# A change to a kernel

A Trainium2 kernel in raw Bass for eight cores. Each change is traced through the code before it is run; then its result is given, and at the end why.

## The inputs

From the reference program:

~~~python
D_MODEL = 1024
BATCH = 32
SEQ = 256
DEPTH = 2
DEC_BATCH = 8
DEC_SEQ = 1024
PAST_LEN = 256
GRID_W = 64
N_LRU_LAYERS = (DEPTH + 1) // 2
N_CM_LAYERS = DEPTH // 2
LRU_WIDTH = D_MODEL
LRU_HEADS = 16
LRU_HEAD_DIM = LRU_WIDTH // LRU_HEADS
CONV_WIDTH = 4
LRU_C = 8.0
CHUNK = 128
CM_WIDTH = D_MODEL
CM_GROUPS = 8
CM_GROUP_DIM = CM_WIDTH // CM_GROUPS
D_FF = int(math.ceil(8 * D_MODEL / 3 / 256) * 256)
N_MOD = 6
EPS = 1e-6
kernel_name = "hybrid_rglru_chunkmlp_diffusion_step"
def setup_inputs(seed: int = 0) -> dict:
    key = jax.random.key(seed)
    ks = iter(jax.random.split(key, 40))
    def nrm(shape, scale):
        return jax.random.normal(next(ks), shape, jnp.float32) * scale
    def gain(shape):
        return 1.0 + nrm(shape, 0.05)
    D, W, F = D_MODEL, LRU_WIDTH, D_FF
    u = jax.random.uniform(next(ks), (N_LRU_LAYERS, 2, W), jnp.float32, 0.9, 0.999)
    s = u ** (1.0 / LRU_C)
    lam = jnp.log(s) - jnp.log1p(-s)
    return {
        "x_prompt": nrm((BATCH, SEQ, D), 1.0),
        "x_sample": nrm((DEC_BATCH, DEC_SEQ, D), 1.0),
        "state_lru": nrm((DEC_BATCH, N_LRU_LAYERS, 2, W), 1.0),
        "c": nrm((DEC_BATCH, D), 1.0),
        "c_ctx": nrm((D,), 1.0),
        "mod_w": nrm((DEPTH, D, N_MOD * D), 0.5 * D ** -0.5),
        "mod_b": nrm((DEPTH, N_MOD * D), 0.02),
        "norm_mix": gain((DEPTH, D)),
        "norm_ffn": gain((DEPTH, D)),
        "lru_w_in": nrm((N_LRU_LAYERS, D, 2 * W), D ** -0.5),
        "lru_conv_w": nrm((N_LRU_LAYERS, CONV_WIDTH, W), CONV_WIDTH ** -0.5),
        "lru_conv_b": nrm((N_LRU_LAYERS, W), 0.02),
        "lru_ga_w": nrm((N_LRU_LAYERS, 2, LRU_HEADS, LRU_HEAD_DIM, LRU_HEAD_DIM), LRU_HEAD_DIM ** -0.5),
        "lru_ga_b": nrm((N_LRU_LAYERS, 2, W), 0.02),
        "lru_gx_w": nrm((N_LRU_LAYERS, 2, LRU_HEADS, LRU_HEAD_DIM, LRU_HEAD_DIM), LRU_HEAD_DIM ** -0.5),
        "lru_gx_b": nrm((N_LRU_LAYERS, 2, W), 0.02),
        "lru_lambda": lam,
        "lru_w_out": nrm((N_LRU_LAYERS, W, D), W ** -0.5),
        "cm_w_in": nrm((N_CM_LAYERS, D, 2 * CM_WIDTH), D ** -0.5),
        "cm_b_in": nrm((N_CM_LAYERS, 2 * CM_WIDTH), 0.02),
        "cm_ln_g": gain((N_CM_LAYERS, CM_WIDTH)),
        "cm_ln_b": nrm((N_CM_LAYERS, CM_WIDTH), 0.02),
        "cm_w_s": nrm((N_CM_LAYERS, CM_GROUPS, CHUNK, CHUNK), CHUNK ** -0.5),
        "cm_b_s": gain((N_CM_LAYERS, CM_GROUPS, CHUNK)),
        "cm_w_out": nrm((N_CM_LAYERS, CM_WIDTH, D), CM_WIDTH ** -0.5),
        "ffn_w_gate": nrm((DEPTH, D, F), D ** -0.5),
        "ffn_w_up": nrm((DEPTH, D, F), D ** -0.5),
        "ffn_w_down": nrm((DEPTH, F, D), F ** -0.5),
        "final_norm": gain((D,)),
    }
~~~

## The kernel

This version passes the check below. Parts that the changes do not touch are left out, as marked.

~~~python
import numpy as np
import concourse.bass as bass
import concourse.mybir as mybir
from concourse.bass_utils import run_bass_kernel_spmd
from contextlib import ExitStack
F32 = mybir.dt.float32
BF16 = mybir.dt.bfloat16
AF = mybir.ActivationFunctionType
ALU = mybir.AluOpType
NCORES = 8
D = 1024
KC = 8
T = 2048
TT = 512
HT = 1024
FF = 2816
# ... lines 17 to 24 left out
def R_GAB(z, c=0): return 176 + z * 8 + c
def R_GXB(z, c=0): return 192 + z * 8 + c
def R_LAM(z, c=0): return 208 + z * 8 + c
def R_BINU(c=0): return 224 + c
def R_LNG(c=0): return 232 + c
# ... lines 30 to 36 stand in the diff
    def __init__(self):
        self.w = None
        self.r = []
class _H:
    def __init__(self, call):
        self.call = call
    def then_inc(self, sem, n):
        self.call.append((sem, n))
# ... lines 45 to 52 left out
    def activation(self, *a, **k):
        return self._rec("activation", a, k)
# ... lines 55 to 60 left out
    def dma_start(self, *a, **k):
        return self._rec("dma_start", a, k)
    def matmul(self, *a, **k):
        return self._rec("matmul", a, k)
# ... lines 65 to 68 left out
    def tensor_copy(self, *a, **k):
        return self._rec("tensor_copy", a, k)
# ... lines 71 to 76 left out
    def transpose(self, *a, **k):
        return self._rec("transpose", a, k)
# ... lines 79 to 108 left out
class Prog:
    def __init__(self):
        self.tasks = []
        self.prio = 1
    def _add(self, eng, fns, rd, wr, extra, dur, prio, func=None, nbytes=0, dsem=None):
# ... lines 114 to 116 left out
        t.dur, t.func, t.nbytes, t.dsem = dur, func, nbytes, dsem
# ... lines 118 to 140 left out
    def op(self, eng, fn, rd=(), wr=(), extra=(), dur=0.7, prio=None, func=None):
        return self._add(eng, [fn], rd, wr, extra, dur, prio, func)
    def group(self, fns, rd=(), wr=(), extra=(), n=512, prio=None, dur=None):
        if dur is None:
            dur = len(fns) * (n / 2.4 + 2.5) / 1000.0
        return self._add("pe", fns, rd, wr, extra, dur, prio)
    def dma(self, eng, dsem, fn, rd=(), wr=(), extra=(), nbytes=0, prio=None):
        return self._add(eng, [fn], rd, wr, extra, 0.9 if eng == "pool" else 0.1, prio, None, nbytes, dsem)
# ... lines 149 to 201 left out
        order.sort(key=lambda t: (t.start, t.seq))
        return order
    def emit(self, order, sems, dsems):
        q = {e: [] for e in ("pe", "act", "dve", "pool", "sp")}
        count = {e: 0 for e in q}
        dcount = {n: 0 for n in dsems}
        known = {e: {} for e in q}
        for t in order:
# ... lines 210 to 212 left out
            for d in t.deps:
                if e == "pe" and d.eng == "pe" and d.dsem is None:
                    continue
                key, val = d.tok
# ... lines 217 to 219 left out
            for key, (val, d) in items:
                if kn.get(key, 0) >= val:
                    continue
                sem = sems[key] if key in sems else dsems[key]
                q[e].append([["wait_ge", (sem, val), {}]])
# ... lines 225 to 229 left out
            if t.dsem is not None:
                dcount[t.dsem] += 16
                t.tok = (t.dsem, dcount[t.dsem])
                t.last.then_inc(dsems[t.dsem], 16)
# ... lines 234 to 240 left out
def snapshot(ress):
    out = set()
    for r in ress:
        if r.w is not None:
            out.add(r.w)
        out.update(r.r)
    return list(out)
class Ring:
    def __init__(self, P, slots):
        self.P, self.slots, self.k = P, slots, 0
    def load(self, fn, nbytes, prio=None):
        name, tile, res = self.slots[self.k % len(self.slots)]
# ... lines 253 to 256 left out
class Banks:
    def __init__(self, ids):
        self.ids, self.i = ids, 0
    def __call__(self):
        b = self.ids[self.i % len(self.ids)]
        self.i += 1
        return b
def emit_program(P, A):
    x_fm, h, FS, MS, reg = A["x_fm"], A["h"], A["FS"], A["MS"], A["reg"]
    rstd, tmpn, tff, pcol, dcol = A["rstd"], A["tmpn"], A["tff"], A["pcol"], A["dcol"]
    pb = A["pb"]
    banks = [pb[:, i, :] for i in range(8)]
    identF, onesB = A["identF"], A["onesB"]
    XR = {(m, tt): Res() for m in range(KC) for tt in range(4)}
    HR = {(m, tt): Res() for m in range(KC) for tt in range(4)}
    FSR = {(j, tl): Res() for j in range(8) for tl in range(2)}
    MSR = {(m, tl): Res() for m in range(KC) for tl in range(2)}
    BANK = [Res() for _ in range(8)]
    RSTD = [Res(), Res()]
    TMPN = [Res(), Res()]
    TFF = [Res() for _ in range(4)]
    CONST = Res()
# ... lines 279 to 281 left out
    ringM = Ring(P, slotsM)
    ringG = Ring(P, ringF.slots + [("rg%d" % i, MS[:, 2 * i:2 * i + 2, :].rearrange("p a b -> p (a b)"), Res()) for i in range(4)])
    ringP = Ring(P, slotsM + [("rt%d" % i, tff[:, i, :].bitcast(BF16), TFF[i]) for i in (1, 2, 3)])
    rot = {"n": 0, "t": 0, "s": 0}
    def nxt(key, n):
        i = rot[key] % n
        rot[key] += 1
        return i
    def tsl(tt):
        return slice(tt * TT, (tt + 1) * TT)
    def col(r, n=1):
        return pcol[:, r:r + n]
    P.prio = 0
    P.op("pool", lambda e: e.memset(identF[:], 0.0), wr=[CONST], dur=0.3)
    P.op("pool", lambda e: e.affine_select(out=identF[:], in_=identF[:], compare_op=ALU.not_equal, fill=1.0,
                                           base=0, pattern=[[-1, 128]], channel_multiplier=1), wr=[CONST], dur=0.3)
    P.op("pool", lambda e: e.memset(onesB[:], 1.0), wr=[CONST], dur=0.3)
    P.op("pool", lambda e: e.memset(A["mhalf"][:, 0:1], -0.5), wr=[CONST], dur=0.2)
    P.op("pool", lambda e: e.memset(A["mhalf"][:, 1:2], EPS), wr=[CONST], dur=0.2)
    P.op("pool", lambda e: e.memset(A["onesrowF"][:], 1.0), wr=[CONST], dur=0.2)
# ... lines 302 to 314 stand in the diff
    P.op("act", lambda e: e.activation(out=dcol[:, SPT:SPT + 16], in_=col(R_LAM(0), 16), func=AF.Exp, scale=-1.0),
         rd=[CONST], wr=[CONST], dur=0.3)
    P.op("act", lambda e: e.activation(out=dcol[:, SPT:SPT + 16], in_=dcol[:, SPT:SPT + 16], func=AF.Ln, bias=1.0),
         rd=[CONST], wr=[CONST], dur=0.3)
    P.op("dve", lambda e: e.tensor_scalar(out=dcol[:, NSP4:NSP4 + 16], in0=dcol[:, SPT:SPT + 16], scalar1=-4.0, scalar2=None,
                                          op0=ALU.mult), rd=[CONST], wr=[CONST], dur=0.2)
    P.op("dve", lambda e: e.tensor_scalar(out=dcol[:, HGA:HGA + 32], in0=col(R_GAB(0), 32), scalar1=0.5, scalar2=None,
                                          op0=ALU.mult), rd=[CONST], wr=[CONST], dur=0.2)
    P.op("dve", lambda e: e.tensor_scalar(out=dcol[:, H0X2:H0X2 + 16], in0=col(R_ST(0), 16), scalar1=2.0, scalar2=None,
                                          op0=ALU.mult), rd=[CONST], wr=[CONST], dur=0.2)
    P.prio = 1
    modT, amod = A["modT"], A["amod"]
    def mod_piece(l, G, kc, prio=None, ring=ringF):
        def desc(slot):
            return slot, A["d_modw"][l, kc * 128:(kc + 1) * 128, G * 2048:(G + 1) * 2048]
        wv, wres = ring.load(desc, 1 << 20, prio=prio)
# ... lines 331 to 336 stand in the diff
        ti = 0
        tv = tff[:, ti, :]
        P.op("dve", lambda e: e.tensor_copy(out=tv, in_=banks[7][:]), rd=[BANK[7]], wr=[TFF[ti]], prio=0)
        P.group([(lambda e, q=q: e.transpose(out=banks[7][:, q * 128:(q + 1) * 128], in_=tv[:, q * 128:(q + 1) * 128],
                                             identity=identF[:])) for q in range(4)], rd=[TFF[ti], CONST], wr=[BANK[7]], prio=0)
# ... lines 342 to 347 left out
        if G == 0:
            for g in range(2):
                P.op("dve", lambda e: e.scalar_tensor_tensor(out=amod[:, l, 0, :, g], in0=modT[:, l, 8:16, g], scalar=1.0,
                                                             in1=col(R_NMIX(l), 8), op0=ALU.add, op1=ALU.mult),
                     rd=[CONST], wr=[MODR[l][G]], dur=0.2, prio=0)
        if G == 2:
            for g in range(2):
                P.op("dve", lambda e: e.scalar_tensor_tensor(out=amod[:, l, 1, :, g], in0=modT[:, l, 32:40, g], scalar=1.0,
                                                             in1=col(R_NFFN(l), 8), op0=ALU.add, op1=ALU.mult),
# ... lines 357 to 385 stand in the diff
                 rd=[XR[(m, tt)] for m in range(2 * q, 2 * q + 2)], wr=[HR[(m, tt)] for m in range(2 * q, 2 * q + 2)], dur=1.04)
        b = gb()
        P.group([(lambda e, kc=kc: e.matmul(banks[b], lhsT=onesB[:], rhs=h[:, kc, tsl(tt)], start=(kc == 0),
                                            stop=(kc == KC - 1))) for kc in range(KC)],
                rd=[HR[(m, tt)] for m in range(KC)] + [CONST], wr=[BANK[b]])
        u = tt % 2
        P.op("act", lambda e: e.activation(out=rstd[:, u, :], in_=banks[b], func=AF.Ln, bias=epsc, scale=1.0 / D),
             rd=[BANK[b], CONST], wr=[RSTD[u]], func="ln")
        P.op("act", lambda e: e.activation(out=rstd[:, u, :], in_=rstd[:, u, :], func=AF.Exp, scale=-0.5), wr=[RSTD[u]], func="exp")
# ... lines 395 to 397 left out
    def norm_apply(l, kind, tt):
# ... lines 399 to 401 left out
        for kc in range(KC):
            ti = nxt("n", 2)
            tv = tmpn[:, ti, :]
            P.op("dve", lambda e: e.scalar_tensor_tensor(
                out=tv, in0=x_fm[:, kc, tsl(tt)], scalar=amod[:, l, kind, kc, g:g + 1], in1=rstd[:, u, :],
                op0=ALU.mult, op1=ALU.mult), rd=[XR[(kc, tt)], RSTD[u], MODR[l][G2]], wr=[TMPN[ti]], dur=0.75)
            P.op("act", lambda e: e.activation(
                out=h[:, kc, tsl(tt)], in_=tv, func=AF.Identity, bias=modT[:, l, jsh * 8 + kc, g:g + 1], scale=1.0),
                rd=[TMPN[ti], MODR[l][G1]], wr=[HR[(kc, tt)]], dur=0.72)
    def resid(l, jgate, m, tt, b, prio=None):
        g = tt // 2
        P.op("dve", lambda e: e.scalar_tensor_tensor(out=x_fm[:, m, tsl(tt)], in0=banks[b], scalar=modT[:, l, jgate * 8 + m, g:g + 1],
                                                     in1=x_fm[:, m, tsl(tt)], op0=ALU.mult, op1=ALU.add),
# ... lines 415 to 422 stand in the diff
        for m in range(KC):
            wv, wres = w128(key, m * 128)
            for tl in range(2):
                b = gb()
                P.group([(lambda e, kc=kc: e.matmul(banks[b], lhsT=wv[:, kc, :], rhs=MS[:, kc, tsl(tl)],
                                                    start=(kc == 0), stop=(kc == KC - 1))) for kc in range(KC)],
                        rd=[wres] + [MSR[(kc, tl)] for kc in range(KC)], wr=[BANK[b]])
                resid(l, 2, m, 2 * hf + tl, b)
    def out_proj_tl(l, key, hf, gb):
# ... lines 432 to 446 stand in the diff
    BF = Banks([0, 1, 2, 3])
    BM = Banks([4, 5, 6])
    def ffn(l, hf, extra=(), mods=(), after=None):
        mods = list(mods)
        first = [True]
        tts = (2 * hf, 2 * hf + 1)
        for (j0, j1) in FGROUPS:
            nj = j1 - j0
            for jp in range(j0, j1, 2):
# ... lines 456 to 463 stand in the diff
                    jj = jp + mm - j0
                    for tl, tt in enumerate(tts):
                        bs = []
                        for wv, wres in w:
                            b = BF()
                            bs.append(b)
                            P.group([(lambda e, kc=kc: e.matmul(banks[b], lhsT=wv[:, kc, mm * 128:(mm + 1) * 128],
                                                                rhs=h[:, kc, tsl(tt)], start=(kc == 0), stop=(kc == KC - 1)))
# ... lines 472 to 476 left out
                        P.op("dve", lambda e: e.scalar_tensor_tensor(out=tv, in0=tv, scalar=1.0, in1=banks[bs[0]],
                                                                     op0=ALU.add, op1=ALU.mult),
                             rd=[BANK[bs[0]]], wr=[TFF[ti]], dur=0.75, prio=1)
                        P.op("dve", lambda e: e.tensor_tensor(out=FS[:, jj, tsl(tl)], in0=tv, in1=banks[bs[1]], op=ALU.mult),
                             rd=[BANK[bs[1]], TFF[ti]], wr=[FSR[(jj, tl)]], extra=extra, dur=0.7, prio=1)
                if mods:
                    mod_piece(*mods.pop(0), prio=2)
            last = after is not None and j1 == 22
# ... lines 485 to 492 stand in the diff
                for mm in range(2):
                    for tl in tls:
                        b = BF()
                        P.group([(lambda e, jj=jj: e.matmul(banks[b], lhsT=wv[:, jj, mm * 128:(mm + 1) * 128],
                                                            rhs=FS[:, jj, tsl(tl)], start=(jj == 0), stop=(jj == nj - 1)))
                                 for jj in range(nj)], rd=[wres] + [FSR[(jj, tl)] for jj in range(nj)], wr=[BANK[b]], prio=5)
                        resid(l, 5, pi * 2 + mm, 2 * hf + tl, b, prio=1)
# ... lines 500 to 513 left out
    xcb = reg[:, o:o + 512].bitcast(BF16); o += 512
    T1 = [reg[:, o:o + 1024], reg[:, o + 1024:o + 2048]]; o += 2048
    T2 = [reg[:, o:o + 1024], reg[:, o + 1024:o + 2048]]; o += 2048
    T3 = [reg[:, o:o + 1024], reg[:, o + 1024:o + 2048]]; o += 2048
    dcv = reg[:, o:o + 512].bitcast(BF16).rearrange("p (u k n) -> p u k n", u=2, k=4); o += 512
    xc = reg[:, o:o + 1024]; o += 1024
# ... lines 520 to 537 left out
    class LRes:
        def __init__(self):
            self.xr, self.xc, self.xcb = Res(), Res(), Res()
            self.T1, self.T2, self.T3 = [Res(), Res()], [Res(), Res()], [Res(), Res()]
        def all(self):
            return [self.xr, self.xc, self.xcb] + self.T1 + self.T2 + self.T3
    LR = [LRes() for _ in range(3)]
    DCV, GWR = [Res(), Res()], [Res(), Res()]
# ... lines 546 to 552 stand in the diff
        else:
            sets = [(LSet(0, 1024), [LR[0], LR[1]])]
        for S, rs in sets:
            P.op("pool", lambda e: e.memset(S.xr, 0.0), wr=[r.xr for r in rs], extra=extra, dur=1.0)
        k = 0
        for c in range(KC):
            u = c % 2
            wx, wxres = w128("d_lru_w_in", c * 128, ring)
# ... lines 561 to 574 left out
            for un in ([0], [1]) if hf == 0 else ([0, 1],):
                S, rs = sets[k % len(sets)]
# ... lines 577 to 579 left out
                rxr, rxc, rxcb = [r.xr for r in rs], [r.xc for r in rs], [r.xcb for r in rs]
                r1, r2, r3 = ([[r.T1[z] for r in rs] for z in range(2)], [[r.T2[z] for r in rs] for z in range(2)],
# ... lines 582 to 594 left out
                for i, tl in enumerate(un):
                    b = gbf()
                    if hf == 0:
                        rk = lambda kk: xs3[:, :, kk:kk + 256]
                        ov = banks[b].rearrange("p (s w) -> p s w", w=256)
                    else:
                        rk = lambda kk: S.xr[:, i * TT + kk:i * TT + kk + TT]
                        ov = banks[b]
# ... lines 603 to 610 stand in the diff
                            b = gbg()
                            isl = slice(i * TT, (i + 1) * TT)
                            P.group([lambda e: e.matmul(banks[b], lhsT=gw[:, u, idx, :], rhs=S.xcb[:, isl], start=True, stop=True)],
# ... lines 614 to 624 stand in the diff
                for z in range(2):
                    P.op("act", lambda e: e.activation(out=S.T2[z], in_=S.T2[z], func=AF.Sqrt, bias=1.0, scale=-1.0),
                         wr=r2[z], dur=0.15 + 0.45 * w, func="sqrt")
                    P.op("dve", lambda e: e.tensor_tensor(out=S.T3[z], in0=S.T3[z], in1=S.T2[z], op=ALU.mult), rd=r2[z],
                         wr=r3[z], dur=0.1 + 0.56 * w)
                    if hf == 0:
                        a4 = S.T1[z].rearrange("p (s w) -> p s w", w=256)
                        P.op("dve", lambda e: e.memset(a4[:, :, 0 if z == 0 else 255], 0.0), wr=r1[z], dur=0.1)
# ... lines 633 to 637 left out
                    P.op("dve", lambda e: e.tensor_tensor_scan(out=dirn(S.T2[z]), data0=dirn(S.T1[z]), data1=dirn(S.T3[z]),
                                                               initial=ini, op0=ALU.mult, op1=ALU.add),
                         rd=r1[z] + r3[z] + [CONST], wr=r2[z], dur=0.1 + 1.12 * w)
                    if hf == 0:
                        h4 = S.T2[z].rearrange("p (s w) -> p s w", w=256)
                        P.op("pool", lambda e: e.tensor_scalar(out=stfm[:, c, 2 * un[0]:2 * un[0] + 2, z], in0=h4[:, :, 255 if z == 0 else 0],
# ... lines 644 to 668 stand in the diff
    VG, VTM = [[Res(), Res()], [Res(), Res()]], [Res(), Res()]
    CRES = WVR + [CCR, WSTR, BINR] + VG[0] + VG[1] + VTM
    cmx = {}
    def cm_setup(gb):
        ex = snapshot(LRES)
        cmx["ex"] = ex
        lnb_row = vg[0][0:1, :]
        bs_row = vg[1][0:1, :].rearrange("p (g n) -> p g n", n=128)
        rs_row = tmpn[0:1, :, :].rearrange("p a b -> p (a b)").rearrange("p (g n) -> p g n", n=128)
# ... lines 678 to 695 stand in the diff
                                              rhs=wsT[:, q * 4 + g, :], start=True, stop=True)) for g in range(4)],
                    rd=[WSTR, CONST], wr=[BANK[b]], n=128)
            P.op("dve", lambda e: e.tensor_copy(out=rs_row[:, q * 4:q * 4 + 4, :], in_=banks[b][0:1, :].rearrange("p (g n) -> p g n", n=128)),
                 rd=[BANK[b]], wr=TMPN)
        for q in range(2):
            b = gb()
            fns = []
# ... lines 703 to 713 left out
    def cm(hf, gb):
# ... lines 715 to 724 left out
        for j in range(8):
            u = j % 2
            tl = j // 4
            tt = 2 * hf + tl
            jsl = slice(hf * HT + j * 128, hf * HT + (j + 1) * 128)
            lsl = slice(j * 128, (j + 1) * 128)
            st = stats[:, u, :]
            for q in range(2):
                b = gb()
                fns = [(lambda e, kc=kc: e.matmul(banks[b], lhsT=h[:, kc, jsl], rhs=wvt[:, kc, q * 512:(q + 1) * 512],
# ... lines 735 to 741 stand in the diff
                     rd=[VG[u][q]], wr=[STAT[u]])
            P.op("dve", lambda e: e.bn_aggr(out=st[:, 12:14], in_=st[:, 0:12]), wr=[STAT[u]], dur=0.21)
            P.op("dve", lambda e: e.tensor_scalar(out=st[:, 14:15], in0=st[:, 13:14], scalar1=EPS, scalar2=None, op0=ALU.add),
                 wr=[STAT[u]], dur=0.16)
            P.op("pool", lambda e: e.tensor_tensor(out=st[:, 15:16], in0=st[:, 14:15], in1=A["mhalf"][:, 0:1], op=ALU.pow),
                 rd=[CONST], wr=[STAT[u]], dur=0.55)
            P.op("dve", lambda e: e.tensor_scalar(out=vtm[u], in0=vg[u], scalar1=st[:, 12:13], scalar2=st[:, 15:16],
                                                  op0=ALU.subtract, op1=ALU.mult), rd=[STAT[u]] + VG[u], wr=[VTM[u]], dur=0.81)
            for q in range(2):
                b = gb()
                P.group([(lambda e, g4=g4: e.matmul(banks[b][:, g4 * 128:(g4 + 1) * 128],
                                                    lhsT=vtm[u][:, (q * 4 + g4) * 128:(q * 4 + g4 + 1) * 128],
                                                    rhs=wsT[:, q * 4 + g4, :], start=True, stop=True))
                         for g4 in range(4)], rd=[VTM[u], WSTR], wr=[BANK[b]], n=160)
                tv = vg[u][:, q * 512:(q + 1) * 512].rearrange("p (g n) -> p g n", n=128)
                gfv = col(R_LNG(4 * q), 4).unsqueeze(2).to_broadcast([128, 4, 128])
                P.op("dve", lambda e: e.tensor_tensor(out=tv, in0=banks[b].rearrange("p (g n) -> p g n", n=128), in1=gfv, op=ALU.mult),
                     rd=[BANK[b], CONST], wr=[VG[u][q]])
            tv = vg[u].rearrange("p (g n) -> p g n", n=128)
            P.op("dve", lambda e: e.tensor_tensor(out=tv, in0=tv, in1=Cc[:], op=ALU.add), rd=[CCR], wr=VG[u], dur=1.22)
# ... lines 762 to 810 stand in the diff
            mod_piece(0, G, kc, prio=2)
    out_proj_tl(0, "d_lru_w_out", 0, BM)
    for tt in (0, 1):
# ... lines 814 to 824 stand in the diff
    cm_setup(BM)
    ffn(0, 0, extra=fsA, mods=[(1, 0, kc) for kc in range(KC)])
    ffn(0, 1, mods=[(1, G, kc) for G in (1, 2) for kc in range(KC)])
    for tt in (0, 1):
        norm_tile(1, 0, tt, BM)
    cm(0, BM)
    for tt in (0, 1):
        norm_tile(1, 1, tt, BM)
    for tt in (2, 3):
        norm_tile(1, 0, tt, BM)
    cm(1, BM)
    for tt in (2, 3):
# ... lines 837 to 848 stand in the diff
_INFO = {}
def build_nc():
    nc = bass.Bass("TRN2", target_bir_lowering=False)
# ... lines 852 to 874 stand in the diff
        A["x_fm"] = sb("x_fm", [128, KC, T], F32)
        A["h"] = sb("h", [128, KC, T], BF16)
        A["FS"] = sb("FS", [128, 8, HT], BF16)
        A["MS"] = sb("MS", [128, KC, HT], BF16)
        A["ringF"] = sb("ringF", [128, 4, 2048], BF16)
        A["ringM"] = sb("ringM", [128, 3, 1024], BF16)
        A["nreg"] = 9232
        A["reg"] = sb("reg", [128, 9232], F32)
        A["rstd"] = sb("rstd", [128, 2, 512], F32)
        A["tmpn"] = sb("tmpn", [128, 2, 512], F32)
        A["tff"] = sb("tff", [128, 4, 512], F32)
        A["pcol"] = sb("pcol", [128, NCOLS], F32)
        A["identF"] = sb("identF", [128, 128], F32)
# ... lines 888 to 894 left out
        A["stfm"] = sb("stfm", [128, KC, 4, 2], F32)
# ... lines 896 to 898 left out
        sems, dsems = {}, {}
        for n in ["pe", "act", "dve", "pool"]:
            sems[n] = es.enter_context(nc.semaphore("s_" + n))
        for n in DNAMES:
            dsems[n] = es.enter_context(nc.semaphore("d_" + n))
        P = Prog()
        outs = emit_program(P, A)
# ... lines 906 to 914 stand in the diff
            for calls in q["pe"]:
                replay(calls, e)
        @block.scalar
        def _(e):
            for calls in q["act"]:
                replay(calls, e)
        @block.vector
        def _(e):
# ... lines 923 to 925 left out
        def _(e):
            for calls in q["pool"]:
                replay(calls, e)
        @block.sync
        def _(e):
            for calls in q["sp"]:
                replay(calls, e)
# ... lines 933 to 952 stand in the diff
    for c in range(8):
        for idx in range(4):
            src = ga if idx < 2 else gx
            z = idx % 2
            for two in range(2):
                gwh[c // 4, two * 64:(two + 1) * 64, c % 4, idx, two * 64:(two + 1) * 64] = src[z, 2 * c + two]
    shared["gwh"] = gwh.reshape(2, 128, 2048)
    def rows(v):
        return f(v).reshape(-1, 128)
    common_rows = [rows(inp["mod_b"]), rows(inp["norm_mix"]), rows(inp["norm_ffn"]), rows(inp["final_norm"]),
                   rows(inp["lru_conv_w"][0]), rows(inp["lru_conv_b"][0]), rows(inp["lru_ga_b"][0]), rows(inp["lru_gx_b"][0]),
# ... lines 964 to 975 stand in the diff
def kernel(**inputs):
    in_maps = _prep_inputs(inputs)
    if "nc" not in _NC_CACHE:
        _NC_CACHE["nc"] = build_nc()
    nc = _NC_CACHE["nc"]
    res = run_bass_kernel_spmd(nc, in_maps, core_ids=list(range(NCORES)))
    y_prompt = np.zeros((32, 256, D), np.float32)
# ... lines 983 to 991 stand in the diff
~~~

## The check

Each version is built for the chip and then run in the instruction-level simulator with its race detector on. The run must end, and the outputs must be finite and agree with the reference within bounds. A version can fail by a data race, a semaphore race, a deadlock, NaN or inf, wrong values, a read of memory that it has not written, or a refusal by the build. The simulator fills memory that was never written with NaN and refuses most reads of bytes that still belong to an earlier tile.

## Change 1, to the kernel above

~~~diff
--- before.py
+++ after.py
@@ -30,7 +30,6 @@
 def R_ST(z, c=0): return 240 + z * 8 + c
 def R_C(c=0): return 256 + c
 def R_CCTX(c=0): return 264 + c
-NROWS = 384
 NCOLS = 272
 class Res:
     __slots__ = ("w", "r")
@@ -302,13 +301,7 @@
     condT = A["condT"]
     P.op("pool", lambda e: e.memset(condT[:], 0.0), wr=[CONST], dur=0.3)
     epsc = A["mhalf"][:, 1:2]
-    PT = Res()
-    ptst = reg[:, 0:384].rearrange("p (g f) -> p g f", f=128)
-    P.dma("sp", "setup", lambda e: e.dma_start(out=ptst, in_=A["d_ptab"].rearrange("(g p) f -> p g f", p=128)), wr=[PT], nbytes=196608)
-    bk = banks[7]
-    P.group([(lambda e, g=g: e.transpose(out=bk[:, g * 128:(g + 1) * 128], in_=ptst[:, g, :], identity=identF[:]))
-             for g in range(3)], rd=[PT, CONST], wr=[BANK[7]], n=512)
-    P.op("dve", lambda e: e.tensor_copy(out=pcol[:], in_=bk[:, 0:NCOLS]), rd=[BANK[7]], wr=[CONST])
+    P.dma("sp", "setup", lambda e: e.dma_start(out=pcol[:], in_=A["d_ptab"]), wr=[CONST], nbytes=139264)
     NSP4, HGA, HGX, H0X2, SPT = 0, 16, 32, 48, 64
     P.op("act", lambda e: e.activation(out=condT[:, :, 0], in_=col(R_CCTX(), 8), func=AF.Silu), rd=[CONST], wr=[CONST], dur=0.3)
     P.op("act", lambda e: e.activation(out=condT[:, :, 1], in_=col(R_C(), 8), func=AF.Silu), rd=[CONST], wr=[CONST], dur=0.3)
@@ -331,6 +324,8 @@
         P.group([(lambda e, blk=blk: e.matmul(banks[7][32 * blk:32 * blk + 32, :], lhsT=condT[:, kc, :],
                                               rhs=wv[:, blk * 512:(blk + 1) * 512], start=(kc == 0), stop=(kc == KC - 1)))
                  for blk in range(4)], rd=[wres, CONST], wr=[BANK[7]], dur=0.6, prio=0)
+        if kc == 5:
+            P.lastmm = P.tasks[-1]
         if kc == KC - 1:
             mod_final(l, G)
     def mod_final(l, G):
@@ -357,29 +352,9 @@
                      rd=[CONST], wr=[MODR[l][G]], dur=0.2, prio=0)
             P.op("dve", lambda e: e.tensor_scalar(out=modT[:, l, 40:48, :], in0=modT[:, l, 40:48, :], scalar1=0.5, scalar2=None,
                                                   op0=ALU.mult), wr=[MODR[l][G]], dur=0.2, prio=0)
-    xstgA = [FS[:, 2 * i:2 * i + 2, :].rearrange("p a b -> p (a b)").bitcast(F32) for i in range(4)]
-    xstgB = [reg[:, 1032 + 1024 * i:1032 + 1024 * (i + 1)] for i in range(4)]
-    XSTG = [[Res() for _ in range(4)] for _ in range(2)]
-    def load_x(hf, gb, j0, j1, extra=()):
-        for j in range(j0, j1):
-            s = nxt("s", 4)
-            xt = (xstgA, xstgB)[hf][s]
-            P.dma("sp", "xs%d" % s, lambda e: e.dma_start(out=xt, in_=A["d_xin"][j * 128:(j + 1) * 128, :]), wr=[XSTG[hf][s]],
-                  nbytes=524288, extra=extra)
-            for hb in range(2):
-                b = gb()
-                P.group([(lambda e, q=q: e.transpose(out=banks[b][:, q * 128:(q + 1) * 128],
-                                                     in_=xt[:, (hb * 4 + q) * 128:(hb * 4 + q + 1) * 128],
-                                                     identity=identF[:])) for q in range(4)],
-                        rd=[XSTG[hf][s], CONST], wr=[BANK[b]], dur=0.7)
-                tt = j // 4
-                dst = x_fm[:, hb * 4:hb * 4 + 4, j * 128:(j + 1) * 128]
-                src = banks[b].rearrange("p (a b) -> p a b", b=128)
-                wr = [XR[(m, tt)] for m in range(hb * 4, hb * 4 + 4)]
-                if hb == 0 or hf == 1:
-                    P.op("dve", lambda e: e.tensor_copy(out=dst, in_=src), rd=[BANK[b]], wr=wr)
-                else:
-                    P.op("act", lambda e: e.activation(out=dst, in_=src, func=AF.Copy), rd=[BANK[b]], wr=wr, dur=0.6)
+    def load_x(tt, extra=()):
+        P.dma("sp", "xs%d" % tt, lambda e: e.dma_start(out=x_fm[:, :, tsl(tt)], in_=A["d_xin"][tt]),
+              wr=[XR[(m, tt)] for m in range(KC)], extra=extra, nbytes=2 << 20)
     def norm_stats(tt, gb):
         for q in range(4):
             P.op("act", lambda e: e.activation(out=h[:, 2 * q:2 * q + 2, tsl(tt)], in_=x_fm[:, 2 * q:2 * q + 2, tsl(tt)], func=AF.Square),
@@ -415,8 +390,7 @@
              rd=[BANK[b], MODR[l][1 if jgate == 2 else 2]], wr=[XR[(m, tt)]], dur=0.75, prio=prio)
     def w128(key, c0, ring=ringM):
         def desc(slot):
-            return (slot.rearrange("p (kc n) -> p kc n", n=128),
-                    A[key][:, c0:c0 + 128].rearrange("(kc p) n -> p kc n", p=128))
+            return slot, A[key][c0 // 128]
         wv, wres = ring.load(desc, 1 << 19)
         return wv.rearrange("p (kc n) -> p kc n", n=128), wres
     def out_proj(l, key, hf, gb):
@@ -432,15 +406,14 @@
         ws = []
         for p in range(4):
             def desc(slot):
-                return (slot.rearrange("p (kc n) -> p kc n", n=256),
-                        A[key][:, p * 256:(p + 1) * 256].rearrange("(kc p) n -> p kc n", p=128))
+                return (slot.rearrange("p (m n) -> p m n", m=2), A[key][2 * p:2 * p + 2].rearrange("m p n -> p m n"))
             wv, wres = ringF.load(desc, 1 << 20)
-            ws.append((wv.rearrange("p (kc n) -> p kc n", n=256), wres))
+            ws.append((wv.rearrange("p (m kc n) -> p m kc n", m=2, n=128), wres))
         for tl in range(2):
             for m in range(KC):
                 wv, wres = ws[m // 2]
                 b = gb()
-                P.group([(lambda e, kc=kc: e.matmul(banks[b], lhsT=wv[:, kc, m % 2 * 128:(m % 2 + 1) * 128], rhs=MS[:, kc, tsl(tl)],
+                P.group([(lambda e, kc=kc: e.matmul(banks[b], lhsT=wv[:, m % 2, kc, :], rhs=MS[:, kc, tsl(tl)],
                                                     start=(kc == 0), stop=(kc == KC - 1))) for kc in range(KC)],
                         rd=[wres] + [MSR[(kc, tl)] for kc in range(KC)], wr=[BANK[b]])
                 resid(l, 2, m, 2 * hf + tl, b)
@@ -456,8 +429,7 @@
                 w = []
                 for key in ("d_ffn_g", "d_ffn_u"):
                     def desc(slot, key=key):
-                        return (slot.rearrange("p (kc n) -> p kc n", n=256),
-                                A[key][l, :, jp * 128:(jp + 2) * 128].rearrange("(kc p) n -> p kc n", p=128))
+                        return slot, A[key][l, jp // 2]
                     wv, wres = ringF.load(desc, 1 << 20, prio=2)
                     w.append((wv.rearrange("p (kc n) -> p kc n", n=256), wres))
                 for mm in range(2):
@@ -485,8 +457,7 @@
             pcs = []
             def dload(pi):
                 def desc(slot):
-                    return (slot[:, 0:nj * 256].rearrange("p (jj n) -> p jj n", n=256),
-                            A["d_ffn_d"][l][j0 * 128:j1 * 128, pi * 256:(pi + 1) * 256].rearrange("(jj p) n -> p jj n", p=128))
+                    return slot[:, 0:nj * 256], A["d_ffn_d"][l, pi][:, j0 * 256:j1 * 256]
                 wv, wres = ringF.load(desc, nj * 256 * 512, prio=2)
                 return wv[:, 0:nj * 256].rearrange("p (jj n) -> p jj n", n=256), wres
             def down(pi, tls, wv, wres):
@@ -546,7 +517,7 @@
     LRES = LR[0].all() + LR[1].all() + DCV + GWR
     stfm = A["stfm"]
     STR = Res()
-    hold_ms, hold_fs = [], []
+    hold_ms = []
     def lru(hf, gbf, gbg, gby, ring, extra=()):
         if hf == 0:
             sets = [(LSet(0, 512), [LR[0]]), (LSet(512, 512), [LR[1]]), (LSet(0, 0, FSF), [LR[2]])]
@@ -603,8 +574,8 @@
                     P.group([(lambda e, kk=kk: e.matmul(ov, lhsT=dcv[:, u, kk, :], rhs=rk(kk), start=(kk == 0), stop=(kk == 3)))
                              for kk in range(4)], rd=rxr + [DCV[u]], wr=[BANK[b]])
                     P.op("dve", lambda e: e.tensor_scalar(out=S.xc[:, i * TT:(i + 1) * TT], in0=banks[b], scalar1=col(R_CONVB(c)),
-                                                          scalar2=None, op0=ALU.add), rd=[BANK[b], CONST], wr=[rxc[i]], extra=hold_fs, dur=0.74)
-                P.op("act", lambda e: e.activation(out=S.xcb, in_=S.xc, func=AF.Copy), rd=rxc, wr=rxcb, extra=hold_fs, dur=0.15 + 0.45 * w)
+                                                          scalar2=None, op0=ALU.add), rd=[BANK[b], CONST], wr=[rxc[i]], dur=0.74)
+                P.op("dve", lambda e: e.tensor_copy(out=S.xcb, in_=S.xc), rd=rxc, wr=rxcb, dur=0.07 + 0.27 * w)
                 for z in range(2):
                     for (idx, dst, dstR, bc) in ((z, S.T1[z], r1[z], HGA), (2 + z, S.T3[z], r3[z], HGX)):
                         for i, tl in enumerate(un):
@@ -614,11 +585,11 @@
                                     rd=[GWR[u], rxcb[i]], wr=[BANK[b]])
                             P.op("act", lambda e: e.activation(out=dst[:, isl], in_=banks[b], func=AF.Tanh,
                                                                bias=dcol[:, bc + z * 8 + c:bc + z * 8 + c + 1], scale=0.5),
-                                 rd=[BANK[b], CONST], wr=[dstR[i]], extra=hold_fs, func="tanh")
+                                 rd=[BANK[b], CONST], wr=[dstR[i]], func="tanh")
                     nsp = dcol[:, NSP4 + z * 8 + c:NSP4 + z * 8 + c + 1]
                     P.op("act", lambda e: e.activation(out=S.T1[z], in_=S.T1[z], func=AF.Exp, bias=nsp, scale=nsp),
                          rd=[CONST], wr=r1[z], dur=0.35 + 0.45 * w, func="exp")
-                    P.op("act", lambda e: e.activation(out=S.T2[z], in_=S.T1[z], func=AF.Square), rd=r1[z], wr=r2[z], extra=hold_fs,
+                    P.op("act", lambda e: e.activation(out=S.T2[z], in_=S.T1[z], func=AF.Square), rd=r1[z], wr=r2[z],
                          dur=0.15 + 0.45 * w)
                     P.op("dve", lambda e: e.scalar_tensor_tensor(out=S.T3[z], in0=S.T3[z], scalar=1.0, in1=S.xc, op0=ALU.add,
                                                                  op1=ALU.mult), rd=rxc, wr=r3[z], dur=0.1 + 0.56 * w)
@@ -644,25 +615,21 @@
                                                                scalar1=0.5, scalar2=None, op0=ALU.mult), rd=r2[z], wr=[STR], dur=1.1)
                 P.op("dve", lambda e: e.tensor_tensor(out=S.T3[0], in0=S.T2[0], in1=S.T2[1], op=ALU.add),
                      rd=r2[0] + r2[1], wr=r3[0], dur=0.1 + 0.56 * w)
+                if hf == 0 and c == 3:
+                    A["_hold"] = [P.tasks[-1]]
                 P.op("dve", lambda e: e.scalar_tensor_tensor(out=MS[:, c, us], in0=S.T3[0], scalar=0.5, in1=MS[:, c, us],
                                                              op0=ALU.mult, op1=ALU.mult), rd=r3[0], wr=[MSR[(c, i)] for i in un],
                      dur=0.1 + 0.56 * w)
         if hf == 0:
-            strow = tmpn.rearrange("p a b -> p (a b)")[0:8, :]
-            for q in range(2):
-                b = gbg()
-                P.group([(lambda e, c4=c4: e.transpose(out=banks[b][0:8, c4 * 128:(c4 + 1) * 128],
-                                                       in_=stfm[:, q * 4 + c4, :, :].rearrange("p s z -> p (s z)"),
-                                                       identity=identF[:])) for c4 in range(4)], rd=[STR, CONST], wr=[BANK[b]], dur=0.8)
-                P.op("dve", lambda e: e.tensor_copy(out=strow[:, q * 512:(q + 1) * 512], in_=banks[b][0:8, :]), rd=[BANK[b]], wr=TMPN)
-            A["_st"] = P.dma("sp", "stout", lambda e: e.dma_start(out=A["d_stout"][:, :], in_=strow), rd=TMPN, nbytes=32768)
+            A["_st"] = P.dma("sp", "stout", lambda e: e.dma_start(out=A["d_stout"], in_=stfm[:].rearrange("p c s z -> p (c s z)")),
+                             rd=[STR], nbytes=32768)
     o = 0
     wvt = reg[:, o:o + 4096].bitcast(BF16).rearrange("p (kc n) -> p kc n", n=1024); o += 4096
     Cc = reg[:, o:o + 1024].rearrange("p (g n) -> p g n", n=128); o += 1024
     wsT = reg[:, o:o + 512].bitcast(BF16).rearrange("p (g n) -> p g n", n=128); o += 512
     vg = [reg[:, o:o + 1024], reg[:, o + 1024:o + 2048]]; o += 2048
     vtm = [reg[:, o:o + 512].bitcast(BF16), reg[:, o + 512:o + 1024].bitcast(BF16)]
-    wsn = reg[:, o:o + 1024].rearrange("p (g n) -> p g n", n=128); o += 1024
+    o += 1024
     binv = reg[0:1, o:o + 512].bitcast(BF16); o += 512
     assert o <= A["nreg"]
     WVR, CCR, WSTR, BINR = [Res() for _ in range(4)], Res(), Res(), Res()
@@ -678,18 +645,11 @@
         P.dma("pool", "binv", lambda e: e.dma_start(out=binv, in_=A["d_cm_b_in"][None, 1024:2048]), wr=[BINR], extra=ex, nbytes=4096)
         for q in range(4):
             P.dma("pool", "wv%d" % q, lambda e: e.dma_start(
-                out=wvt[:, :, q * 256:(q + 1) * 256],
-                in_=A["d_cm_w_in"][:, 1024 + q * 256:1024 + (q + 1) * 256].rearrange("(kc p) n -> p kc n", p=128)),
+                out=wvt[:, 2 * q:2 * q + 2, :], in_=A["d_cm_w_v"][:, 2 * q:2 * q + 2, :]),
                 wr=[WVR[q]], extra=ex, nbytes=1 << 20)
-        P.dma("sp", "su0", lambda e: e.dma_start(out=wsn, in_=A["d_cm_w_s"].rearrange("g p q -> p g q")), wr=VTM, extra=ex, nbytes=524288)
+        P.dma("pool", "su0", lambda e: e.dma_start(out=wsT[:], in_=A["d_cm_w_s"]), wr=[WSTR], extra=ex, nbytes=524288)
         P.dma("sp", "su1", lambda e: e.dma_start(out=lnb_row, in_=A["d_cm_ln_b"][None, :]), wr=VG[0], extra=ex, nbytes=4096)
         P.dma("sp", "su2", lambda e: e.dma_start(out=bs_row, in_=A["d_cm_b_s"][None, :, :]), wr=VG[1], extra=ex, nbytes=4096)
-        for q in range(2):
-            b = gb()
-            P.group([(lambda e, g=g: e.transpose(out=banks[b][:, g * 128:(g + 1) * 128], in_=wsn[:, q * 4 + g, :],
-                                                 identity=identF[:])) for g in range(4)], rd=VTM + [CONST], wr=[BANK[b]], dur=0.8)
-            P.op("dve", lambda e: e.tensor_copy(out=wsT[:, q * 4:q * 4 + 4, :], in_=banks[b].rearrange("p (g n) -> p g n", n=128)),
-                 rd=[BANK[b]], wr=[WSTR], extra=ex)
         for q in range(2):
             b = gb()
             P.group([(lambda e, g=g: e.matmul(banks[b][0:1, g * 128:(g + 1) * 128], lhsT=onesB[:, 0:1],
@@ -735,7 +695,7 @@
                                                   start=(kc == 0), stop=False)) for kc in range(KC)]
                 fns.append(lambda e: e.matmul(banks[b], lhsT=onesB[0:1, :], rhs=binv[:, q * 512:(q + 1) * 512],
                                               start=False, stop=True))
-                P.group(fns, rd=[HR[(kc, tt)] for kc in range(KC)] + [WVR[2 * q], WVR[2 * q + 1], BINR, CONST], wr=[BANK[b]])
+                P.group(fns, rd=[HR[(kc, tt)] for kc in range(KC)] + WVR + [BINR, CONST], wr=[BANK[b]])
                 P.op("act", lambda e: e.activation(out=vg[u][:, q * 512:(q + 1) * 512], in_=banks[b], func=AF.Gelu_apprx_tanh),
                      rd=[BANK[b]], wr=[VG[u][q]], dur=0.6, func="gelu")
                 P.op("dve", lambda e: e.bn_stats(out=st[:, q * 6:(q + 1) * 6], in_=vg[u][:, q * 512:(q + 1) * 512]),
@@ -762,49 +722,32 @@
             P.op("dve", lambda e: e.tensor_tensor(out=MS[:, :, lsl], in0=tv, in1=MS[:, :, lsl], op=ALU.mult),
                  rd=VG[u], wr=[MSR[(m, tl)] for m in range(KC)], dur=1.22)
         out_proj(1, "d_cm_w_out", hf, gb)
-    ystg = [reg[:, i * 1024:(i + 1) * 1024] for i in range(2)]
-    YSTG = [[Res(), Res()], [Res(), Res()]]
     youts = []
-    def final_tile(tt, gb, extra):
+    def final_tile(tt, gb):
         norm_stats(tt, gb)
         u = tt % 2
         for kc in range(KC):
             P.op("dve", lambda e: e.scalar_tensor_tensor(out=x_fm[:, kc, tsl(tt)], in0=x_fm[:, kc, tsl(tt)],
                                                          scalar=col(R_FN(kc)), in1=rstd[:, u, :], op0=ALU.mult,
                                                          op1=ALU.mult), rd=[RSTD[u], CONST], wr=[XR[(kc, tt)]], dur=0.75)
-        for j in range(tt * 4, tt * 4 + 4):
-            s_ = j % 2
-            for hb in range(2):
-                b = gb()
-                P.group([(lambda e, q=q: e.transpose(out=banks[b][:, q * 128:(q + 1) * 128],
-                                                     in_=x_fm[:, hb * 4 + q, j * 128:(j + 1) * 128], identity=identF[:]))
-                         for q in range(4)], rd=[XR[(m, tt)] for m in range(hb * 4, hb * 4 + 4)] + [CONST], wr=[BANK[b]], dur=0.8)
-                dst = ystg[s_][:, hb * 512:(hb + 1) * 512]
-                if hb == 0:
-                    P.op("dve", lambda e: e.tensor_copy(out=dst, in_=banks[b]), rd=[BANK[b]], wr=[YSTG[s_][hb]], extra=extra)
-                else:
-                    P.op("act", lambda e: e.activation(out=dst, in_=banks[b], func=AF.Copy), rd=[BANK[b]], wr=[YSTG[s_][hb]],
-                         extra=extra, dur=0.6)
-            youts.append(P.dma("sp", "ys%d" % s_, lambda e: e.dma_start(out=A["d_yout"][j * 128:(j + 1) * 128, :], in_=ystg[s_]),
-                               rd=YSTG[s_], nbytes=524288))
+            if kc % 2 == 1:
+                youts.append(P.dma("sp", "ys%d" % (tt % 2), lambda e: e.dma_start(
+                    out=A["d_yout"][tt][:, kc - 1:kc + 1, :], in_=x_fm[:, kc - 1:kc + 1, tsl(tt)]),
+                    rd=[XR[(kc - 1, tt)], XR[(kc, tt)]], nbytes=524288))
     B0 = Banks([0, 1, 2, 3, 4, 5, 6])
     P.prio = 0
-    load_x(0, B0, 0, 4)
+    load_x(0)
     norm_stats(0, B0)
     for kc in range(KC):
         mod_piece(0, 0, kc, prio=0, ring=ringG)
-    B1 = Banks([1])
-    load_x(0, B1, 4, 8)
-    norm_stats(1, B1)
+    load_x(1, extra=[P.lastmm])
+    norm_stats(1, B0)
     for tt in (0, 1):
         norm_apply(0, 0, tt)
     P.prio = 1
     hold_ms.extend(snapshot([sl[2] for sl in ringG.slots[4:]]))
-    hold_fs.extend(snapshot(XSTG[0]))
-    lru(0, Banks([2, 3]), Banks([4, 5, 6]), Banks([0]), ringP, extra=snapshot([PT]))
+    lru(0, Banks([2, 3]), Banks([1, 4, 5, 6]), Banks([0]), ringP)
     hold_ms.clear()
-    hold_fs.clear()
-    lruA = snapshot(LR[0].all() + LR[1].all() + [PT])
     fsA = snapshot(LR[2].all())
     for G in (1, 2):
         for kc in range(KC):
@@ -814,11 +757,12 @@
         norm_tile(0, 1, tt, BM)
     P.prio = 2
     BX = Banks([0, 1, 2])
-    load_x(1, BX, 8, 16, extra=lruA)
+    for tt in (2, 3):
+        load_x(tt, extra=A["_hold"])
     for tt in (2, 3):
         norm_tile(0, 0, tt, BX)
     P.prio = 1
-    lru(1, BM, BM, BM, ringM, extra=snapshot(XSTG[1]))
+    lru(1, BM, BM, BM, ringM)
     out_proj(0, "d_lru_w_out", 1, BM)
     for tt in (2, 3):
         norm_tile(0, 1, tt, BM)
@@ -837,12 +781,11 @@
         norm_tile(1, 1, tt, BM)
     ffn(1, 0)
     BZ = Banks([4, 5, 6, 7])
-    cx = snapshot(CRES)
     P.prio = 3
     for tt in (0, 1):
-        final_tile(tt, BZ, cx)
+        final_tile(tt, BZ)
     P.prio = 1
-    ffn(1, 1, after=lambda tt: final_tile(tt, BZ, cx))
+    ffn(1, 1, after=lambda tt: final_tile(tt, BZ))
     return youts + [A["_st"]]
 DNAMES = ["rf0", "rf1", "rf2", "rf3", "rm0", "rm1", "rm2", "setup", "xs0", "xs1", "xs2", "xs3", "rt1", "rt2", "rt3", "rg0", "rg1", "rg2", "rg3", "gw0", "gw1", "stout",
           "binv", "wv0", "wv1", "wv2", "wv3", "su0", "su1", "su2", "ys0", "ys1"]
@@ -852,23 +795,24 @@
     A = {}
     def din(name, shape):
         return nc.dram_tensor(name, shape, F32, kind="ExternalInput").ap()
-    A["d_xin"] = din("xin", [T, D])
-    A["d_ptab"] = din("ptab", [NROWS, 128])
+    A["d_xin"] = din("xin", [4, 128, KC, TT])
+    A["d_ptab"] = din("ptab", [128, NCOLS])
     A["d_modw"] = din("modw", [2, D, 6 * D])
-    A["d_lru_w_in"] = din("lru_w_in", [D, 2 * D])
+    A["d_lru_w_in"] = din("lru_w_in", [16, 128, D])
     A["d_gwh"] = din("gwh", [2, 128, 2048])
-    A["d_lru_w_out"] = din("lru_w_out", [D, D])
-    A["d_cm_w_in"] = din("cm_w_in", [D, 2 * D])
+    A["d_lru_w_out"] = din("lru_w_out", [8, 128, D])
+    A["d_cm_w_in"] = din("cm_w_in", [8, 128, D])
+    A["d_cm_w_v"] = din("cm_w_v", [128, KC, D])
     A["d_cm_b_in"] = din("cm_b_in", [2 * D])
     A["d_cm_ln_b"] = din("cm_ln_b", [D])
-    A["d_cm_w_s"] = din("cm_w_s", [8, 128, 128])
+    A["d_cm_w_s"] = din("cm_w_s", [128, 8, 128])
     A["d_cm_b_s"] = din("cm_b_s", [8, 128])
-    A["d_cm_w_out"] = din("cm_w_out", [D, D])
-    A["d_ffn_g"] = din("ffn_g", [2, D, FF])
-    A["d_ffn_u"] = din("ffn_u", [2, D, FF])
-    A["d_ffn_d"] = din("ffn_d", [2, FF, D])
-    A["d_yout"] = nc.dram_tensor("yout", [T, D], F32, kind="ExternalOutput").ap()
-    A["d_stout"] = nc.dram_tensor("stout", [8, D], F32, kind="ExternalOutput").ap()
+    A["d_cm_w_out"] = din("cm_w_out", [8, 128, D])
+    A["d_ffn_g"] = din("ffn_g", [2, 11, 128, 2048])
+    A["d_ffn_u"] = din("ffn_u", [2, 11, 128, 2048])
+    A["d_ffn_d"] = din("ffn_d", [2, 4, 128, 22 * 256])
+    A["d_yout"] = nc.dram_tensor("yout", [4, 128, KC, TT], F32, kind="ExternalOutput").ap()
+    A["d_stout"] = nc.dram_tensor("stout", [128, 64], F32, kind="ExternalOutput").ap()
     with ExitStack() as es:
         def sb(name, shape, dt):
             return es.enter_context(nc.sbuf_tensor(name, shape, dt))
@@ -906,9 +850,12 @@
         order = P.schedule()
         _INFO["order"] = order
         q = P.emit(order, sems, dsems)
+        tot = {}
         for t in outs:
             key, val = t.tok
-            q["sp"].append([["wait_ge", (dsems[key], val), {}]])
+            tot[key] = max(tot.get(key, 0), val)
+        for key in sorted(tot):
+            q["sp"].append([["wait_ge", (dsems[key], tot[key]), {}]])
         block = es.enter_context(nc.Block())
         @block.tensor
         def _(e):
@@ -933,20 +880,24 @@
     return nc
 def _prep_inputs(inp):
     f = lambda a: np.ascontiguousarray(np.asarray(a, dtype=np.float32))
+    def tiles(w):
+        w = f(w)
+        return f(w.reshape(8, 128, w.shape[1] // 128, 128).transpose(2, 1, 0, 3)).reshape(-1, 128, D)
     xp, xs = f(inp["x_prompt"]), f(inp["x_sample"])
     shared = {
         "modw": f(inp["mod_w"]),
-        "lru_w_in": f(inp["lru_w_in"][0]),
-        "lru_w_out": f(inp["lru_w_out"][0]),
-        "cm_w_in": f(inp["cm_w_in"][0]),
+        "lru_w_in": tiles(inp["lru_w_in"][0]),
+        "lru_w_out": tiles(inp["lru_w_out"][0]),
+        "cm_w_in": tiles(inp["cm_w_in"][0][:, :1024]),
+        "cm_w_v": f(f(inp["cm_w_in"][0])[:, 1024:].reshape(8, 128, D).transpose(1, 0, 2)),
         "cm_b_in": f(inp["cm_b_in"][0]),
         "cm_ln_b": f(inp["cm_ln_b"][0]),
-        "cm_w_s": f(inp["cm_w_s"][0]),
+        "cm_w_s": f(f(inp["cm_w_s"][0]).transpose(2, 0, 1)),
         "cm_b_s": f(inp["cm_b_s"][0]),
-        "cm_w_out": f(inp["cm_w_out"][0]),
-        "ffn_g": f(inp["ffn_w_gate"]),
-        "ffn_u": f(inp["ffn_w_up"]),
-        "ffn_d": f(inp["ffn_w_down"]),
+        "cm_w_out": tiles(inp["cm_w_out"][0]),
+        "ffn_g": f(f(inp["ffn_w_gate"]).reshape(2, 8, 128, 11, 256).transpose(0, 3, 2, 1, 4)).reshape(2, 11, 128, 2048),
+        "ffn_u": f(f(inp["ffn_w_up"]).reshape(2, 8, 128, 11, 256).transpose(0, 3, 2, 1, 4)).reshape(2, 11, 128, 2048),
+        "ffn_d": f(f(inp["ffn_w_down"]).reshape(2, 22, 128, 4, 256).transpose(0, 3, 2, 1, 4)).reshape(2, 4, 128, 22 * 256),
     }
     ga, gx = f(inp["lru_ga_w"][0]), f(inp["lru_gx_w"][0])
     gwh = np.zeros((2, 128, 4, 4, 128), np.float32)
@@ -964,12 +915,11 @@
                    rows(inp["lru_lambda"][0]), rows(inp["cm_b_in"][0][:1024]), rows(inp["cm_ln_g"][0])]
     in_maps = []
     for i in range(NCORES):
-        tab = np.zeros((NROWS, 128), np.float32)
         r = np.concatenate(common_rows + [rows(inp["state_lru"][i, 0]), rows(inp["c"][i]), rows(inp["c_ctx"])], axis=0)
-        tab[:r.shape[0]] = r
         m = dict(shared)
-        m["xin"] = np.ascontiguousarray(np.concatenate([xp[4 * i:4 * i + 4].reshape(1024, D), xs[i]], axis=0))
-        m["ptab"] = tab
+        x = np.concatenate([xp[4 * i:4 * i + 4].reshape(1024, D), xs[i]], axis=0)
+        m["xin"] = f(x.reshape(4, TT, KC, 128).transpose(0, 3, 2, 1))
+        m["ptab"] = f(r.T)
         in_maps.append(m)
     return in_maps
 _NC_CACHE = {}
@@ -983,9 +933,9 @@
     y_sample = np.zeros((8, 1024, D), np.float32)
     new_state = np.zeros((32, 1, 2, D), np.float32)
     for i in range(NCORES):
-        y = np.asarray(res.results[i]["yout"], dtype=np.float32)
+        y = np.asarray(res.results[i]["yout"], dtype=np.float32).reshape(4, 128, KC, TT).transpose(0, 3, 2, 1).reshape(T, D)
         y_prompt[4 * i:4 * i + 4] = y[:1024].reshape(4, 256, D)
         y_sample[i] = y[1024:]
-        st = np.asarray(res.results[i]["stout"], dtype=np.float32)
-        new_state[4 * i:4 * i + 4, 0] = st.reshape(4, 2, D)
+        st = np.asarray(res.results[i]["stout"], dtype=np.float32).reshape(128, KC, 4, 2)
+        new_state[4 * i:4 * i + 4, 0] = st.transpose(2, 3, 1, 0).reshape(4, 2, D)
     return (y_prompt, y_sample, new_state)
~~~

### Trace

**Step 1. The hunks in order.**
- `NROWS` goes. `pcol` is filled by one DMA on "setup" in place of a staging tile in `reg`, three transposes in bank 7 and a copy.
- `mod_piece` records `P.lastmm` at kc 5.
- `load_x(tt)` moves 2 MiB straight into `x_fm` on "xs0".."xs3". The FS and `reg` staging goes.
- `w128`, `out_proj_tl`, `ffn` and `dload` read host-tiled DRAM.
- `hold_fs` goes. The `xcb` copy moves from act to dve. `_hold` is recorded.
- The state output is stored directly from `stfm`.
- `cm_setup`: `wvt` is loaded in kc pairs, `wsT` by a casting pool DMA on "su0". `wsn` goes, and `cm` reads all of `WVR`.
- `final_tile` stores from `x_fm`, four DMAs per tile on "ys0"/"ys1".
- The main sequence loses `lruA`, `cx` and the extras, and the gate banks gain bank 1.
- DRAM shapes, host packing, the tail waits and unpacking change.

**Step 2. `pcol`.** Does the transposed table have 272 columns in the old order? mod_b gives 96 rows, the norms 16, 16 and 8 (136), conv 32 and 8 (176, which equals `R_GAB`), gates 16 and 16 (208, `R_LAM`), lambda 16, binu 8, lng 8 (240, `R_ST`), state 16 (256), c 8 (264), c_ctx 8 (272). `f(r.T)` is [128, 272], as in `din("ptab", [128, NCOLS])`. The copy is fp32 to fp32, so the sync queue may issue it. Its `wr=[CONST]` puts the Silu and Exp reads, which name `rd=[CONST]`, behind "setup" at 16. Bank 7 and `reg[0:384]` simply lose a user. `PT` waited on nothing else, so dropping its snapshots frees no hazard.

**Step 3. `load_x`.** `x.reshape(4, TT, KC, 128).transpose(0, 3, 2, 1)` gives [tile, p, kc, t], feature kc*128+p, and the destination `x_fm[:, :, tsl(tt)]` is [128, 8, 512]. Each "xs" semaphore gets one DMA, so a wait for 16 has one meaning. The eight `XR[(m, tt)]` are written, and `norm_stats` reads them. `P.lastmm` exists before `load_x(1)`, because the kc loop 0..7 of `mod_piece` runs first and passes kc 5. `A["_hold"]` is set in `lru(0)` at c 3, by the T3 addition for un [0] and then for un [1], before the loads of tiles 2 and 3. Both extras name earlier tasks, so no cycle forms.

**Step 4. FS and `reg` aliasing.** Can the LRU sets now overwrite something still being read? `hold_fs` guarded the staging in FS, and no DMA writes there any more. `lruA` guarded `xstgB` in `reg`, also gone. `fsA` still orders `ffn(0, 0)` behind LR[2]. The left-out lines 520 to 594 are not seen; a use of `hold_fs` there cannot be judged.

**Step 5. Weight tiles.** `tiles` yields [block, p, kc, n], and `A[key][c0 // 128]` is [128, 1024], the width of a ringM slot and of `tff[:, i, :].bitcast(BF16)`. `lru_w_in` has 16 blocks, `cm_w_in` 8. The w128 call on `cm_w_in` is left out; its bias column `R_BINU` covers just the first 1024.
For `out_proj_tl` at p=3, blocks 6 and 7 land as [p, 2, 1024]. At m=7, `wv[:, 1, kc, :]` is block 7, and 2*8*128 = 2048 fills the slot.
For `ffn` at jp=20, index 10 is the last of 11, and the layout [p, kc, 256] fits `n=256`. Would an odd jp break `jp // 2`? The loop consumes pairs, each mm writing `jj = jp + mm - j0`, so groups that start at 0 with even lengths keep jp even; `FGROUPS` itself is left out.
For `dload` with j0=16, j1=22, columns 4096:5632 are six 256-wide blocks, matching `nj * 256`. The host transpose gives [l, pi, p, j, n]. The layouts agree.

**Step 6. `xcb` on dve.** `tensor_copy` from fp32 SBUF to bf16 SBUF is legal. It reads `rxc`, written on the same engine. The Trainium skill's VectorE page warns that the drain does not make a same-engine read-after-write safe. `emit` skips a wait only where `e == "pe" and d.eng == "pe"`, so dve waits on its own semaphore here. The gate matmuls read `rxcb[i]` and wait on dve.

**Step 7. State output.** Only the last writer of `STR` is stored as `w`. Does the DMA cover all 32 writes? Each is `wr=[STR]` on pool, so each depends on the one before, and the wait on the last reaches all. Per c: un 0 and 1, two sequences each, z 0 and 1, so all 64 columns are written. Later `hf == 1` trips skip the write. The host's `transpose(2, 3, 1, 0)` restores [s, z, c*128+p].

**Step 8. `cm_setup`.** `d_cm_w_v` is [p, kc, n], and q loads kc 2q and 2q+1 with every column. A half-width matmul needs all eight kc, and `+ WVR +` now names all four. `transpose(2, 0, 1)` of w_s gives [q, g, p], what the removed PE transposes made. A cast needs the GpSimd queue, by the DMA page of the Trainium skill, and both loads use "pool".
`wsn` used to carry `ex` into `VTM`. Who now keeps `vtm` behind the LRU accesses to the same `reg` bytes? The first `vtm[0]` write has `rd=[STAT[u]] + VG[u]`. `VG[0]` is first written by "su1" with `extra=ex`, and the gelu write of `vg[0]` comes after it; `vtm[1]` follows `VG[1]` and "su2" likewise. The order is therefore transitive: ex, DMA, act, dve. `wsT` itself carries `extra=ex`, and the column-sum group waits through `rd=[WSTR, CONST]`. The offset `o` still grows by 1024, so `binv` stays in place.

**Step 9. Output.** Four DMAs of one tile can be in flight on "ys0", then four more for tile 2. The skill's DMA page warns that a wait at an intermediate count may pass early. Is there one? A dependent would have to write `XR` after the final scale, and none does: `ffn(1, 1)` touches tiles 2 and 3, whose final scale follows its `resid` through `XR`. The tail waits only for `tot[key]`, 8*16 = 128 on each of ys0 and ys1, which needs every increment. With the old per-task loop, values such as 16 would have been ambiguous; the maximum replaces them. Each pair DMA names both scaled `XR` blocks. The host's `transpose(0, 3, 2, 1)` inverts the packing.

**Step 10. Banks.** `norm_stats(1, B0)` draws from 0 to 6 while `mod_piece` keeps 7. Bank 1 in the gate list is also used by norms, and every use names `BANK[b]`; PE writes wait on the reader's semaphore. No two engines meet in a bank.

**Step 11. Weighing.** No fault was found in layouts, semaphores or aliasing. The riskiest new access is the `vtm` write without its direct `ex`, closed by `rd=[STAT[u]] + VG[u]` behind "su1"/"su2" with `extra=ex`. Next comes the shared "ys" count, closed by waiting for the total. What remains is left-out lines. The forecast is that it passes.

Verdict before the run: it passes the check (chance of passing: 88 in 100).

### Result

The version passed the check. It also gave the right result on a Trainium2 chip.

## Why change 1 passed

A near version failed with a semaphore race:

~~~text
SemaphoreRace: SP (I-12691) waits for semaphore $134 d_ys0 >= 16, which can be met by SP (I-12660) (incremented it to 16) and also by SP (I-12682) (incremented it to 128): on hardware the wait may pass after either.
~~~

From that version to this one:

~~~diff
--- before.py
+++ after.py
@@ -851,7 +851,10 @@
         _INFO["order"] = order
         q = P.emit(order, sems, dsems)
+        tot = {}
         for t in outs:
             key, val = t.tok
-            q["sp"].append([["wait_ge", (dsems[key], val), {}]])
+            tot[key] = max(tot.get(key, 0), val)
+        for key in sorted(tot):
+            q["sp"].append([["wait_ge", (dsems[key], tot[key]), {}]])
         block = es.enter_context(nc.Block())
         @block.tensor
~~~

The easiest place to break was the kernel tail. `final_tile` now sends four stores per tile on `"ys%d" % (tt % 2)`, each guarded only by the `XR` of its two blocks, so several can be in flight on one semaphore. Tiles 0 and 2 share ys0: eight stores, 8*16 = 128.

The near version kept `q["sp"].append([["wait_ge", (dsems[key], val), {}]])` per store, so the first wait asked for 16. The message names that wait, `d_ys0 >= 16`, and says I-12660 (to 16) or I-12682 (to 128) can meet it.

This version keeps `tot[key] = max(tot.get(key, 0), val)` and waits once per semaphore, for a count that needs every store.

In the earlier passing kernel the same loop was protected by staging: each store read `ystg[s_]`, and the next copies into it named `wr=[YSTG[s_][hb]]`, so one store's completion preceded the next one's issue on that semaphore.

The deciding rule comes from the message, and the DMA skill page agrees: two DMAs in flight on one semaphore can fill an intermediate count early. The near version was not run on a chip.

The trace in hindsight. The forecast was right. Step 9 decided it: it counted 8*16 = 128, said that the old values "such as 16 would have been ambiguous", and named the maximum as what replaces them; the near version's message shows just that race. One sentence of step 6 is too wide: `emit` also skips a wait where `kn.get(key, 0) >= val`, a count already recorded as known to that engine; the passing run bears its conclusion out. Step 4 rests partly on lines 520 to 594, step 5 on `FGROUPS` and the left-out `w128` call for `cm_w_in`, and steps 6, 7 and 10 on the left-out parts of `_add` and `emit`. The result settles these doubts for the simulator, and the chip run gave the right result too. Step 11 ranked `vtm` as riskier than the ys count; the chain that step 8 gave through "su1" and "su2" holds, but the near failure lay in the count.

To carry over. When a change removes a staging buffer between stores that share a DMA semaphore, check whether the buffer's reuse was what kept one store in flight at a time; if so, a wait for less than the full total on that semaphore races unless each increment that it does not count is ordered after the wait or after the increments that it counts.
